# A change to a kernel

A Trainium2 kernel in Tile. Each change is traced through the code before it is run; then its result is given, and at the end why.

## The inputs

From the reference program:

~~~python
D_MODEL = 2048
BATCH = 1
SEQ = 256
DEPTH = 2
N_MIXERS = 2
N_A_LAYERS = (DEPTH + 1) // 2
N_B_LAYERS = DEPTH // 2
EPS = 1e-6
NEG = -1e30
A_HEAD_DIM = 128
A_HEADS_PER_GROUP = 4
A_PATTERNS = ((128, 1), (512, 4), (2048, 16))
A_N_GROUPS = len(A_PATTERNS)
A_HEADS = A_HEADS_PER_GROUP * A_N_GROUPS
A_QKV_W = A_HEADS * A_HEAD_DIM
A_OUT_W = A_HEADS_PER_GROUP * A_HEAD_DIM
QBLK = 128
CHUNK = 128
B_GROUPS = 12
B_GROUP_W = 128
B_W = B_GROUPS * B_GROUP_W
MEM_LEN = 256
MEM_HEADS = 4
MEM_HEAD_DIM = 128
MEM_W = MEM_HEADS * MEM_HEAD_DIM
A_IN = 3 * A_QKV_W + MEM_W
A_OUT_IN = A_OUT_W + MEM_W
B_IN = 2 * B_W + MEM_W
B_OUT_IN = B_W + MEM_W
FF = 5632
CONV_W = 3
kernel_name = "hybrid_dilated_sgu_memory_encoder"
_drawn_inputs = setup_inputs
def setup_inputs(seed: int = 0) -> dict:
    key = jax.random.key(seed)
    ks = jax.random.split(key, 20)
    def nrm(k, shape, scale):
        return jax.random.normal(k, shape, jnp.float32) * scale
    D = D_MODEL
    return {
        "x": nrm(ks[0], (BATCH, SEQ, D), 1.0),
        "mem": nrm(ks[1], (BATCH, MEM_LEN, D), 1.0),
        "mix_norm_g": 1.0 + nrm(ks[2], (DEPTH, D), 0.02),
        "ffn_norm_g": 1.0 + nrm(ks[3], (DEPTH, D), 0.02),
        "mem_norm_g": 1.0 + nrm(ks[4], (DEPTH, D), 0.02),
        "w_mem_kv": nrm(ks[5], (DEPTH, D, 2 * MEM_W), D ** -0.5),
        "a_w_in": nrm(ks[6], (N_A_LAYERS, D, A_IN), D ** -0.5),
        "a_w_out": nrm(ks[7], (N_A_LAYERS, A_OUT_IN, D), A_OUT_IN ** -0.5),
        "b_w_in": nrm(ks[8], (N_B_LAYERS, D, B_IN), D ** -0.5),
        "b_v_norm_g": 1.0 + nrm(ks[9], (N_B_LAYERS, B_W), 0.02),
        "b_w_s": nrm(ks[10], (N_B_LAYERS, B_GROUPS, CHUNK, CHUNK), CHUNK ** -0.5),
        "b_s_bias": 1.0 + nrm(ks[11], (N_B_LAYERS, B_GROUPS, CHUNK), 0.02),
        "b_w_out": nrm(ks[12], (N_B_LAYERS, B_OUT_IN, D), B_OUT_IN ** -0.5),
        "ffn_w_up": nrm(ks[13], (DEPTH, D, 2 * FF), D ** -0.5),
        "ffn_conv_w": nrm(ks[14], (DEPTH, CONV_W, 2 * FF), CONV_W ** -0.5),
        "ffn_conv_b": nrm(ks[15], (DEPTH, 2 * FF), 0.02),
        "ffn_w_down": nrm(ks[16], (DEPTH, FF, D), FF ** -0.5),
        "final_norm_g": 1.0 + nrm(ks[17], (D,), 0.02),
    }
def setup_inputs(seed=0):
    import zlib
    import numpy as np
    out = dict(_drawn_inputs(seed))
    spreads = {}
    factors = {'mix_norm_g': 3.373,
     'mem_norm_g': 8.0,
     'b_v_norm_g': 27.246,
     'b_s_bias': 29.713,
     'final_norm_g': 7.958,
     'ffn_norm_g': 8.0,
     'ffn_conv_b': 8.0}
    for name, (base, spread) in spreads.items():
        noise = np.random.default_rng([zlib.crc32(name.encode()), seed]).standard_normal(out[name].shape)
        drawn = base * np.exp(spread * noise) if base else spread * noise
        out[name] = jnp.asarray(drawn.astype(out[name].dtype))
    for name, factor in factors.items():
        out[name] = (out[name] * factor).astype(out[name].dtype)
    return out
~~~

## The kernel

This version passes the check below. Parts that the changes do not touch are left out, as marked.

~~~python
from contextlib import ExitStack
from functools import partial
import concourse.bass as bass
import concourse.tile as tile
from concourse import mybir
from concourse._compat import with_exitstack
from concourse.masks import make_identity
F16 = mybir.dt.float16
F32 = mybir.dt.float32
I32 = mybir.dt.int32
AF = mybir.ActivationFunctionType
ALU = mybir.AluOpType
AX = mybir.AxisListType
P = 128
T = 256
D = 2048
KD = D // P
# ... lines 18 to 24 stand in the diff
NG = 3
BG = 12
E_SCALE = 128 ** -0.5
SLOPES = [2.0 ** (-8.0 * (i + 1) / 12) for i in range(12)]
DILATION = (1, 4, 16)
SIDE = (64, 64, 64)
SW = 64.0
S_CAT = (1.0, 0.25)
S_ACT = 0.125
# ... lines 34 to 39 stand in the diff
@with_exitstack
def trunk(ctx: ExitStack, tc: tile.TileContext, xT, memT, par, w, wsT, sbias, out):
    nc = tc.nc
# ... lines 43 to 59 stand in the diff
    km = pool.tile([P, NH, 2 * T], F16, name="km")
    vm = pool.tile([P, 2, 2, FG], F16, name="vm")
    qm = pool.tile([P, NH, 2 * T], F16, name="qm")
    pending = []
    fine = [0]
# ... lines 65 to 78 stand in the diff
            f = slice(n * KC * FG // loads, (n + 1) * KC * FG // loads)
            nc.sync.dma_start(out=raw[:, f], in_=src[:, f])
        for n in range(pieces):
# ... lines 82 to 113 stand in the diff
                for k in range(KC):
                    kk = c * KC + k
                    ah = act[:, kk, t * P:(t + 1) * P]
                    al = act[:, kk, T + t * P:T + (t + 1) * P]
                    PE.matmul(ps[t], ah, hi[:, k, :], start=(kk == 0), stop=False)
                    PE.matmul(ps[t], ah, lo[:, k, :], start=False, stop=False)
# ... lines 120 to 139 stand in the diff
        S.activation(s, mean, AF.Sqrt)
        V.reciprocal(dst, s)
        V.tensor_tensor(q, dst, dst, op=ALU.mult)
        V.scalar_tensor_tensor(q, q, -0.5, mean, op0=ALU.mult, op1=ALU.mult)
        V.scalar_tensor_tensor(dst, q, 1.5, dst, op0=ALU.add, op1=ALU.mult)
# ... lines 145 to 165 stand in the diff
                S.activation(self.sum4, src, AF.Square)
                return
            sq = mp.tile([P, KC, T], F32, name="sq4")
            S.activation(sq, src, AF.Square)
            V.tensor_tensor(self.sum4, self.sum4, sq, op=ALU.add)
            if c == KD // KC - 1:
                V.tensor_tensor(self.sum4[:, :2, :], self.sum4[:, :2, :], self.sum4[:, 2:, :], op=ALU.add)
                self.part, self.last = self.sum4[:, 0, :], [self.sum4[:, 1, :]]
        def rstd(self, r_tok, idle=False):
            if idle:
                keep_clock(WARM[1])
            ps = misc.tile([P, FG], F32, name="misc")
            parts = [self.part] + self.last
            for i, sq in enumerate(parts):
                for t in range(2):
                    PE.matmul(ps[:, t:t + 1], sq[:, t * P:(t + 1) * P], ones[:, :1], start=(i == t == 0), stop=(i == len(parts) - 1 and t == 1))
            if idle:
                keep_clock(WARM[2])
            mean = tmp.tile([P, 2], F32, name="mean")
            V.tensor_scalar(mean, ps[:, :2], 1.0 / D, EPS, op0=ALU.mult, op1=ALU.add)
            rsqrt(r_tok, mean, 2)
    def over_partitions(r_tok):
        dg = tmp.tile([P, 2, P], F32, name="dg", bufs=1)
        V.tensor_scalar(dg[:, 0, :], ident, r_tok[:, 0:1], None, op0=ALU.mult)
        S.activation(dg[:, 1, :], ident, AF.Copy, scale=r_tok[:, 1:2])
# ... lines 191 to 197 stand in the diff
        if idle:
            keep_clock(WARM[3])
        for k in range(KD):
            h = tmp.tile([P, T], F32, name="h")
            o, i, s = h, src[:, k, :], r
            if halves:
                o = h.rearrange("p (a t) -> p a t", a=2)
# ... lines 205 to 215 stand in the diff
    def products(out, pairs):
        pairs = [(a[i], b[j]) for a, b in pairs for i, j in ((0, 0), (0, 1), (1, 0))]
        for n, (a, b) in enumerate(pairs):
            PE.matmul(out, a, b, start=(n == 0), stop=(n == len(pairs) - 1))
    def softmax(dst, s, scale, n):
        m = tmp.tile([P, n], F32, name=f"sm_m{n}")
        l = tmp.tile([P, n], F32, name=f"sm_l{n}")
        r = tmp.tile([P, n], F32, name=f"sm_r{n}")
        e = s
        if n > 1:
            e = at[-1].tile([P, FG], F32, name="s").rearrange("p (n f) -> p n f", n=n)
        V.tensor_reduce(m, s, axis=AX.X, op=ALU.max)
# ... lines 228 to 236 left out
        ps = misc.tile([P, FG], F32, name="misc").bitcast(F16).rearrange("p (b t) -> p b t", b=8)
# ... lines 238 to 241 left out
    def mem_attention(cat, k0, scale):
        pf, pT = {}, {}
        def scores(h):
            ps = misc.tile([P, FG], F32, name="misc")
            for t in range(2):
                q = [qm[:, h, i * T + t * P:i * T + (t + 1) * P] for i in range(2)]
                k = [km[:, h, i * T:(i + 1) * T] for i in range(2)]
                products(ps[:, t * T:(t + 1) * T], [(q, k)])
            pf[h] = at[-1].tile([P, 2, 2, T], F16, name="pf")
            softmax(pf[h], ps.rearrange("p (t s) -> p t s", t=2), E_SCALE / (S_QKV * S_QKV), 2)
        def turn(h):
            pT[h] = transposed([pf[h][:, i, t, m * P:(m + 1) * P] for i in range(2) for m in range(2) for t in range(2)])
        def values(h):
            po = misc.tile([P, FG], F32, name="misc")
            products(po[:, :T], [([vm[:, m, i, h * P:(h + 1) * P] for i in range(2)],
                                  [pT[h][:, i * 4 + m * 2:i * 4 + m * 2 + 2, :].rearrange("p a t -> p (a t)")
                                   for i in range(2)]) for m in range(2)])
# ... lines 259 to 306 stand in the diff
            cat = mp.tile([P, 2 * NH, 2 * T], F16, name="cat")
            v = mp.tile([P, 2, 2, NH * NG * P], F16, name="v")
# ... lines 309 to 316 stand in the diff
                V.tensor_scalar(dist, dist, float(-T), None, op0=ALU.add)
                S.activation(dist, dist, AF.Abs)
                V.tensor_scalar(near, dist, float(SIDE[0]), NEG, op0=ALU.is_gt, op1=ALU.mult)
                for g in (1, 2):
                    V.tensor_scalar(dj, di[:, 1, :], DILATION[g] - 1, None, op0=ALU.bitwise_and)
                    V.tensor_scalar(comb[:, g - 1, :], dj, 0.0, NEG, op0=ALU.is_gt, op1=ALU.mult)
            def v_out(g):
                def f(t, ps):
                    c = slice(g * FG, (g + 1) * FG)
                    split_n(v[:, t, 0, c], v[:, t, 1, c], ps, S_QKV / SW)
# ... lines 327 to 347 stand in the diff
                                       (slice(4, 6), slice(1, 3), near[:, 1:3, :], 0)):
                        V.scalar_tensor_tensor(bias[h][:, o, :], dist[:, d, :], -SLOPES[g * NH + h], z,
                                               op0=ALU.mult, op1=ALU.add)
                ps = misc.tile([P, FG], F32, name="misc")
                b = 0
                while b < 4:
                    g, a = cols[t][b]
                    n = 2 if g == 0 else 1
                    q = [qk[h][:, g, i * T + t * P:i * T + (t + 1) * P] for i in range(2)]
                    k = [qk[h][:, NG + g, i * T + a * P:i * T + (a + n) * P] for i in range(2)]
                    products(ps[:, b * P:(b + n) * P], [(q, k)])
                    b += n
                s = mt.tile([P, FG], F32, name="s").unsqueeze(1)
                V.scalar_tensor_tensor(s[:, 0, :], ps, E_SCALE / (S_QKV * S_QKV),
                                       bias[h][:, 2 - 2 * t:6 - 2 * t, :].rearrange("p b t -> p (b t)"),
                                       op0=ALU.mult, op1=ALU.add)
                pf[h, t] = mt.tile([P, 2, 1, FG], F16, name="pf")
                softmax(pf[h, t], s, 1.0, 1)
            def turn(h, t):
                pT[h, t] = transposed([pf[h, t][:, i, 0, b * P:(b + 1) * P] for i in range(2) for b in range(4)])
            def values(h, t):
                if t == 0:
                    po[h] = misc.tile([P, FG], F32, name="misc")
                products(po[h][:, t * P:(t + 1) * P],
                         [([v[:, a, i, (h * NG + g) * P:(h * NG + g + 1) * P] for i in range(2)],
                           [pT[h, t][:, i * 4 + b, :] for i in range(2)]) for b, (g, a) in enumerate(cols[t])])
# ... lines 374 to 397 stand in the diff
            nc.sync.dma_start(out=ws, in_=wsT.rearrange("p g q -> p (g q)"))
            nc.sync.dma_start(out=sb, in_=sbias)
            split_n(wss[:, 0, :], wss[:, 1, :], ws, SW)
            V.tensor_scalar(bv, prm[:, C_BV:C_BV + BG], 1.0 / (SW * S_QKV), None, op0=ALU.mult)
            def v_out(g):
# ... lines 403 to 417 stand in the diff
                rsqrt(rs, ss, 2)
                V.tensor_scalar(rs, rs, S_QKV, None, op0=ALU.mult)
                for c in range(3):
# ... lines 421 to 495 stand in the diff
    norm_split(xs, x, C_FFN + KD, squares, idle=True)
    squares = Squares()
    ffn(1, squares)
    r_tok = tmp.tile([P, 2], F32, name="r_tok")
    squares.rstd(r_tok, True)
    r = over_partitions(r_tok)
    k = 0
    for n in (1, 3, 4, 4, 4):
        V.tensor_tensor(x[:, k:k + n, :], x[:, k:k + n, :], r.unsqueeze(1).to_broadcast([P, n, T]), op=ALU.mult)
        nc.sync.dma_start(out=out[:, k:k + n, :], in_=x[:, k:k + n, :])
        k += n
def kernel(**inputs):
    import numpy as np
    import concourse.bacc as bacc
    from concourse.bass_utils import run_bass_kernel_spmd as run
    a = {k: np.asarray(v) for k, v in inputs.items()}
    def blocks(m, kc=KC):
        k, f = m.shape
        fw = KC * FG // kc
        return np.ascontiguousarray(m.reshape(k // (kc * P), kc, P, f // fw, fw).transpose(3, 0, 2, 1, 4))
    def cols(v):
        return v.reshape(-1, P).T
    def rows_t(m):
# ... lines 519 to 541 stand in the diff
    par += [cols(a["final_norm_g"]), cols(a["b_v_norm_g"][0])]
    par += [cols(a["ffn_conv_w"][i][q]) for i in range(2) for q in range(3)]
    par += [cols(a["ffn_conv_b"][i]) for i in range(2)]
    arrays["par"] = np.ascontiguousarray(np.concatenate(par, axis=1))
    arrays["wsT"] = np.ascontiguousarray(a["b_w_s"][0].transpose(2, 0, 1))
    arrays["sbias"] = np.ascontiguousarray(np.broadcast_to(a["b_s_bias"][0][None], (P, BG, P)))
    nc = bacc.Bacc("TRN2", target_bir_lowering=False, num_devices=1)
    ap = {n: nc.dram_tensor(n, v.shape, mybir.dt.from_np(v.dtype), kind="ExternalInput").ap()
          for n, v in arrays.items()}
    out = nc.dram_tensor("outT", (P, KD, T), F32, kind="ExternalOutput").ap()
# ... lines 552 to 557 left out
~~~

## The check

Each version is built for the chip and then run in the instruction-level simulator with its race detector on. The run must end, and the outputs must be finite and agree with the reference within bounds. A version can fail by a data race, a semaphore race, a deadlock, NaN or inf, wrong values, a read of memory that it has not written, or a refusal by the build. The simulator fills memory that was never written with NaN and refuses most reads of bytes that still belong to an earlier tile. Tile gives a tile its slot at its first write; tiles of one tag take their slots in the order in which the code first writes them, while other ready work may be reordered; a deadlock over slots is found when the kernel is built. The race detector takes semaphore waits and drains, with what follows from them, as order. Queue order serves between TensorE's matmuls and transposes, except in the row-tile case below; on another engine it does not order a compute instruction's write after an earlier compute instruction's read, whatever the distance. It also counts as data races, when nothing orders them, two engines on one PSUM bank and 32-partition quadrant, reads included; two matmuls from different row tiles of one tiling mode into one bank and quadrant; and two Pool instructions in which different Q7 cores both read or both write the same 16 partitions, the cores being counted from each operand's start partition. A wait on an engine's compute instruction covers its earlier compute instructions. Most reads of SBUF or PSUM bytes last written under another tensor's name are refused, padding included.

## Change 1, to the kernel above

~~~diff
--- before.py
+++ after.py
@@ -18,7 +18,9 @@
 FF = 5632
 FT = FF // P
 KC = 4
+KB = 8
 FG = 512
+PW = 2 * P
 EPS = 1e-6
 NEG = -1e30
 NH = 4
@@ -34,6 +36,10 @@
 S_QKV = 16.0
 S_P = 16384.0
 PIECES, FINE = 2, 8
+CX = 4096.0
+UP_FORM = (False, True)
+IN_FORM = (False, True)
+DOWN_K = 32
 WARM = (36, 32, 36, 24)
 C_MEM, C_MIX, C_FFN, C_FIN, C_BV, C_CW, C_CB = 0, 32, 64, 96, 112, 124, 124 + 528
 C_ALL = C_CB + 176
@@ -43,17 +49,19 @@
     V, S, PE = nc.vector, nc.scalar, nc.tensor
     pool = ctx.enter_context(tc.tile_pool(name="pool", bufs=1))
     wraw = ctx.enter_context(tc.tile_pool(name="wraw", bufs=3))
-    wsp = ctx.enter_context(tc.tile_pool(name="wsp", bufs=4))
+    wsp = ctx.enter_context(tc.tile_pool(name="wsp", bufs=3))
+    wsum = ctx.enter_context(tc.tile_pool(name="wsum", bufs=2))
     tmp = ctx.enter_context(tc.tile_pool(name="tmp", bufs=2))
-    acc = ctx.enter_context(tc.tile_pool(name="acc", bufs=5, space=bass.MemoryType.PSUM))
+    acc = ctx.enter_context(tc.tile_pool(name="acc", bufs=3, space=bass.MemoryType.PSUM))
+    accb = ctx.enter_context(tc.tile_pool(name="accb", bufs=2, space=bass.MemoryType.PSUM))
     misc = ctx.enter_context(tc.tile_pool(name="misc", bufs=3, space=bass.MemoryType.PSUM))
     x = pool.tile([P, KD, T], F32, name="x")
     xs = pool.tile([P, KD, 2 * T], F16, name="xs")
+    xu = pool.tile([P, KD, 2 * T], F16, name="xu")
     prm = pool.tile([P, C_ALL], F32, name="prm")
     ident = pool.tile([P, P], F32, name="ident")
     ident16 = pool.tile([P, P], F16, name="ident16")
     ones = pool.tile([P, P], F32, name="ones")
-    busy = pool.tile([P, P], F16, name="busy")
     rm = pool.tile([P, 2], F32, name="rm")
     rmb = pool.tile([P, T], F32, name="rmb")
     ms = pool.tile([P, KD, 2 * T], F16, name="ms")
@@ -65,14 +73,14 @@
     def step():
         if pending:
             pending.pop(0)()
-    def block(name, g, c, kc=KC, loads=1, beside=None):
+    def block_n(name, g, c, loads=1, beside=None):
         step()
         pieces = FINE if fine[0] > 0 else PIECES
         fine[0] -= 1
         raw = wraw.tile([P, KC * FG], F32, name="raw")
-        src = w[name][g, c].rearrange("p k f -> p (k f)")
         hi = wsp.tile([P, KC * FG], F16, name="whi")
         lo = wsp.tile([P, KC * FG], F16, name="wlo")
+        src = w[name][g, c].rearrange("p k f -> p (k f)")
         for n in range(loads):
             if beside is not None:
                 beside(n)
@@ -82,32 +90,109 @@
             f = slice(n * KC * FG // pieces, (n + 1) * KC * FG // pieces)
             S.activation(hi[:, f], raw[:, f], AF.Copy, scale=SW)
             V.scalar_tensor_tensor(lo[:, f], raw[:, f], SW, hi[:, f], op0=ALU.mult, op1=ALU.subtract)
-        return hi.rearrange("p (k f) -> p k f", k=kc), lo.rearrange("p (k f) -> p k f", k=kc)
-    def project_t(name, g, act, nk, evac, kc=KC, before=None, loads=1, beside=None):
-        nj = KC * FG // kc // P
-        ps = [acc.tile([P, 2 * T], F32, name="acc") for _ in range(nj)]
-        for c in range(nk // kc):
+        return hi.rearrange("p (k f) -> p k f", k=KC), lo.rearrange("p (k f) -> p k f", k=KC)
+    def block_t(name, g, k0, kc, form):
+        step()
+        pieces = FINE if fine[0] > 0 else PIECES
+        fine[0] -= 1
+        raw = wraw.tile([P, KC * FG], F32, name="raw")
+        hi = wsp.tile([P, KC * FG], F16, name="whi")
+        lo = wsp.tile([P, KC * FG], F16, name="wlo")
+        n = 2 * kc * P
+        src = w[name][g, k0 * P * PW:(k0 + kc) * P * PW].rearrange("(p x) -> p x", p=P)
+        rows = [z[:, :n].rearrange("p (j f) -> p j f", j=2) for z in (raw, hi, lo)]
+        nc.sync.dma_start(out=raw[:, :n], in_=src)
+        tiles = [z[:, :n].rearrange("p (j k f) -> p j k f", j=2, k=kc) for z in (hi, lo)]
+        if not form:
+            for i in range(pieces):
+                f = slice(i * kc * P // pieces, (i + 1) * kc * P // pieces)
+                r, h, l = (z[:, :, f] for z in rows)
+                S.activation(h, r, AF.Copy, scale=SW)
+                V.scalar_tensor_tensor(l, r, SW, h, op0=ALU.mult, op1=ALU.subtract)
+            return tiles
+        r, h, l = rows
+        s2 = wsum.tile([P, KB * P], F16, name="ws2")
+        s41 = wsum.tile([P, KC * FG], F16, name="ws41")
+        S.activation(hi[:, :n], raw[:, :n], AF.Copy, scale=SW)
+        S.activation(raw[:, :n], raw[:, :n], AF.Copy, scale=SW * CX)
+        V.scalar_tensor_tensor(l[:, 0, :], h[:, 0, :], -CX, r[:, 0, :], op0=ALU.mult, op1=ALU.add)
+        V.scalar_tensor_tensor(l[:, 1, :], h[:, 1, :], -1.0 - CX, r[:, 1, :], op0=ALU.mult, op1=ALU.add)
+        V.tensor_tensor(s2[:, :n // 2], l[:, 1, :], l[:, 0, :], op=ALU.subtract)
+        V.tensor_tensor(s41[:, :n].rearrange("p (j f) -> p j f", j=2), h,
+                        s2[:, :n // 2].unsqueeze(1).to_broadcast([P, 2, n // 2]), op=ALU.add)
+        return tiles + [s2[:, :n // 2].rearrange("p (k f) -> p k f", k=kc),
+                        s41[:, :n].rearrange("p (j k f) -> p j k f", j=2, k=kc)]
+    def project_t(name, g, act, nk, evac, sums=None, form=0, before=None):
+        a = acc.tile([P, FG], F32, name="acc")
+        b = accb.tile([P, FG], F32, name="accb") if form else None
+        done = [0, 0]
+        blocks = [(k0, min(KB, nk - k0)) for k0 in range(0, nk, KB)]
+        last = [blocks[-1][0] + blocks[-1][1], min(form, nk)]
+        def mm(bank, at, n, weights, moving, stop=False):
+            PE.matmul((a, b)[bank][:, at:at + n], weights, moving, start=done[bank] == 0, stop=stop)
+            done[bank] = 1
+        for c, (k0, kc) in enumerate(blocks):
             if before is not None:
                 before(c)
-            hi, lo = block(name, g, c, kc, *((loads, beside) if c == 0 else ()))
-            for j in range(nj):
-                if 2 * j == nj:
+            parts = block_t(name, g, k0, kc, k0 < form)
+            hi, lo = parts[:2]
+            end = k0 + kc == nk
+            if k0 < form:
+                s2, s41 = parts[2:]
+                for k in range(kc):
+                    mm(0, 0, T, hi[:, 0, k, :], act(k0 + k)[:, :T])
+                    mm(0, 0, P, hi[:, 0, k, :], act(k0 + k)[:, T:T + P])
+                step()
+                for k in range(kc):
+                    mm(0, T, T, hi[:, 1, k, :], act(k0 + k)[:, :T])
+                    mm(0, T, P, hi[:, 1, k, :], sums(k0 + k)[:, 3 * P:])
+                stop = k0 + kc == last[1]
+                for k in range(kc):
+                    mm(1, 0, P, lo[:, 0, k, :], act(k0 + k)[:, :P])
+                for k in range(kc):
+                    mm(1, P, P, lo[:, 1, k, :], sums(k0 + k)[:, 2 * P:3 * P])
+                for k in range(kc):
+                    mm(1, 3 * P, P, s2[:, k, :], sums(k0 + k)[:, P:2 * P])
+                for k in range(kc):
+                    mm(1, 2 * P, P, s41[:, 1, k, :], sums(k0 + k)[:, :P], stop=stop and k == kc - 1)
+                for k in range(kc):
+                    mm(0, P, P, s41[:, 0, k, :], act(k0 + k)[:, T + P:], stop=end and k == kc - 1)
+                continue
+            for j in range(2):
+                if j == 1:
                     step()
-                f = slice(j * P, (j + 1) * P)
-                for k in range(kc):
-                    kk = c * kc + k
-                    PE.matmul(ps[j], hi[:, k, f], act[:, kk, :], start=(kk == 0), stop=False)
-                for k in range(kc):
-                    kk = c * kc + k
-                    PE.matmul(ps[j][:, T:], lo[:, k, f], act[:, kk, :T], start=False, stop=(kk == nk - 1))
-        for j in range(nj):
-            evac(j, ps[j])
-    def project_n(name, g, act, nk, evac, before=None):
+                for k in range(kc):
+                    mm(0, j * T, T, hi[:, j, k, :], act(k0 + k)[:, :T])
+                    mm(0, j * T, T, hi[:, j, k, :], act(k0 + k)[:, T:])
+                for k in range(kc):
+                    mm(0, j * T, T, lo[:, j, k, :], act(k0 + k)[:, :T], stop=end and j == 1 and k == kc - 1)
+        if not form:
+            evac(g, a.rearrange("p (j t) -> p j t", j=2))
+            return
+        r = tmp.tile([P, FG], F32, name="wr", bufs=1)
+        q = tmp.tile([P, 3 * P], F32, name="wq", bufs=1)
+        S.activation(r[:, :P], b[:, :P], AF.Copy, scale=1.0 / CX)
+        S.activation(q, b[:, P:], AF.Copy, scale=1.0 / CX)
+        v = q[:, 2 * P:]
+        V.tensor_tensor(v, v, r[:, :P], op=ALU.add)
+        V.tensor_tensor(r[:, P:3 * P].rearrange("p (a t) -> p a t", a=2), q[:, :2 * P].rearrange("p (a t) -> p a t", a=2),
+                        v.unsqueeze(1).to_broadcast([P, 2, P]), op=ALU.add)
+        V.tensor_tensor(r[:, 3 * P:], r[:, P:2 * P], q[:, P:2 * P], op=ALU.add)
+        V.tensor_tensor(r, a, r, op=ALU.add)
+        evac(g, r.rearrange("p (j t) -> p j t", j=2))
+    def form_sums(d, a):
+        a1, a2, l1, l2 = (a[:, :, i * P:(i + 1) * P] for i in range(4))
+        s1, s2, s3, s4 = (d[:, :, i * P:(i + 1) * P] for i in range(4))
+        V.scalar_tensor_tensor(s1, l2, CX, a2, op0=ALU.mult, op1=ALU.add)
+        V.tensor_tensor(s2, a1, s1, op=ALU.subtract)
+        V.tensor_tensor(s3, a2, a1, op=ALU.subtract)
+        V.scalar_tensor_tensor(s4, s2, 1.0 / CX, l1, op0=ALU.mult, op1=ALU.add)
+    def project_n(name, g, act, nk, evac, before=None, loads=1, beside=None):
         ps = [acc.tile([P, FG], F32, name="acc") for _ in range(2)]
         for c in range(nk // KC):
             if before is not None:
                 before(c)
-            hi, lo = block(name, g, c)
+            hi, lo = block_n(name, g, c, *((loads, beside) if c == 0 else ()))
             for t in range(2):
                 if t == 1:
                     step()
@@ -120,20 +205,14 @@
                     PE.matmul(ps[t], al, hi[:, k, :], start=False, stop=(kk == nk - 1))
         for t in range(2):
             evac(t, ps[t])
-    def join(dst, ps):
-        b = tmp.tile([P, T], F32, name="jb")
-        S.activation(b, ps[:, T:], AF.Copy)
-        V.tensor_tensor(dst, ps[:, :T], b, op=ALU.add)
     def split(dst, src, scale):
         S.activation(dst[:, :, :T], src, AF.Copy, scale=scale)
-        V.scalar_tensor_tensor(dst[:, :, T:], src, scale, dst[:, :, :T], op0=ALU.mult, op1=ALU.subtract)
+        V.scalar_tensor_tensor(dst[:, :, T:2 * T], src, scale, dst[:, :, :T], op0=ALU.mult, op1=ALU.subtract)
     def split_n(hi, lo, src, scale):
         S.activation(hi, src, AF.Copy, scale=scale)
         V.scalar_tensor_tensor(lo, src, scale, hi, op0=ALU.mult, op1=ALU.subtract)
-    def join_split(dst, ps):
-        a = tmp.tile([P, T], F32, name="ja")
-        join(a, ps)
-        split_n(dst[:, :T], dst[:, T:], a, S_QKV / SW)
+    def split_pair(dst, src):
+        split_n(dst[:, :, :T], dst[:, :, T:], src, S_QKV / SW)
     def rsqrt(dst, mean, n):
         s = tmp.tile([P, n], F32, name=f"rq_s{n}", bufs=1)
         q = tmp.tile([P, n], F32, name=f"rq_q{n}", bufs=1)
@@ -145,21 +224,21 @@
     def keep_clock(n):
         ps = misc.tile([P, FG], F32, name="misc")
         for _ in range(n):
-            PE.matmul(ps[:, :P], busy, busy, start=True, stop=True)
+            PE.matmul(ps[:, :P], ident16, ident16, start=True, stop=True)
     class Squares:
-        def add(self, k, src):
-            if k == 0:
-                self.part = tmp.tile([P, T], F32, name="part", bufs=1)
-                self.last = [tmp.tile([P, T], F32, name="sqlast") for _ in range(2)]
-                S.activation(self.part, src, AF.Square)
-            elif k >= KD - 2:
-                S.activation(self.last[k - KD + 2], src, AF.Square)
+        def add(self, g, src):
+            if g == 0:
+                self.sum2 = tmp.tile([P, 2, T], F32, name="part", bufs=1)
+                S.activation(self.sum2, src, AF.Square)
             else:
-                sq = tmp.tile([P, T], F32, name="sq")
+                sq = tmp.tile([P, 2, T], F32, name="sq", bufs=1)
                 S.activation(sq, src, AF.Square)
-                V.tensor_tensor(self.part, self.part, sq, op=ALU.add)
-            if k == 4:
-                S.activation(tmp.tile([P, 1], F32, name="warm"), self.part[:, :1], AF.Sqrt)
+                if g == KD // 2 - 1:
+                    self.part, self.last = self.sum2[:, 0, :], [self.sum2[:, 1, :], sq[:, 0, :], sq[:, 1, :]]
+                else:
+                    V.tensor_tensor(self.sum2, self.sum2, sq, op=ALU.add)
+            if g == 2:
+                S.activation(tmp.tile([P, 1], F32, name="warm"), self.sum2[:, 0, :1], AF.Sqrt)
         def add_chunk(self, c, src, mp):
             if c == 0:
                 self.sum4 = mp.tile([P, KC, T], F32, name="sum4", bufs=2)
@@ -191,7 +270,7 @@
         ps = misc.tile([P, FG], F32, name="misc")
         PE.matmul(ps[:, :T], ones, dg.rearrange("p a t -> p (a t)"), start=True, stop=True)
         return ps[:, :T]
-    def norm_split(dst, src, col, squares, halves=False, idle=False):
+    def norm_split(dst, src, col, squares, halves=False, idle=False, sums=True):
         r_tok = tmp.tile([P, 2], F32, name="r_tok")
         squares.rstd(r_tok, idle)
         r = over_partitions(r_tok)
@@ -205,11 +284,12 @@
                 i, s = (z.rearrange("p (t a) -> p a t", a=2) for z in (i, s))
             V.scalar_tensor_tensor(o, i, prm[:, col + k:col + k + 1], s, op0=ALU.mult, op1=ALU.mult)
             split(dst[:, k:k + 1, :], h.unsqueeze(1), 1.0)
-    def k_out(j, ps):
-        a = tmp.tile([P, T], F32, name="ja")
-        join(a, ps)
-        V.tensor_tensor(a, a, rmb, op=ALU.mult)
-        split_n(km[:, j, :T], km[:, j, T:], a, 1.0)
+            if sums and k % 4 == 3:
+                form_sums(xu[:, k - 3:k + 1, :], dst[:, k - 3:k + 1, :])
+    def k_out(g, src):
+        a = tmp.tile([P, 2, T], F32, name="ja", bufs=1)
+        V.tensor_tensor(a, src, rmb.unsqueeze(1).to_broadcast([P, 2, T]), op=ALU.mult)
+        split_n(km[:, 2 * g:2 * g + 2, :T], km[:, 2 * g:2 * g + 2, T:], a, 1.0)
     def v_out(t, ps):
         split_n(vm[:, t, 0, :], vm[:, t, 1, :], ps, rm[:, t:t + 1])
     at = []
@@ -259,48 +339,53 @@
             split(cat[:, k0 + h:k0 + h + 1, :], po[:, :T].unsqueeze(1), scale / (S_QKV * S_P))
         s, t, v = ([partial(f, h) for h in range(NH)] for f in (scores, turn, values))
         return [s[0], s[1], t[0], s[2], v[0], t[1], s[3], v[1], t[2], v[2], t[3], v[3]]
-    def residual(name, act, nk, scale, squares, halves=False, last=False):
-        def add_out(g):
-            def f(j, ps):
-                xx = x[:, g * 4 + j, :]
-                o, a, b = xx, ps[:, :T], ps[:, T:]
-                if halves:
-                    o = xx.rearrange("p (t a) -> p a t", a=2)
-                    a, b = (z.rearrange("p (a t) -> p a t", a=2) for z in (a, b))
-                V.scalar_tensor_tensor(o, a, scale, o, op0=ALU.mult, op1=ALU.add)
-                V.scalar_tensor_tensor(o, b, scale, o, op0=ALU.mult, op1=ALU.add)
-                squares.add(g * 4 + j, xx)
-                if last:
-                    S.activation(xx, xx, AF.Copy, scale=prm[:, C_FIN + g * 4 + j:C_FIN + g * 4 + j + 1])
-            return f
-        for g in range(4):
-            project_t(name, g, act, nk, add_out(g))
+    def residual(name, act, nk, scale, squares, halves=False, last=False, sums=None, form=0):
+        def add_out(g, src):
+            xx = x[:, 2 * g:2 * g + 2, :]
+            if halves:
+                for j in range(2):
+                    o = xx[:, j, :].rearrange("p (t a) -> p a t", a=2)
+                    V.scalar_tensor_tensor(o, src[:, j, :].rearrange("p (a t) -> p a t", a=2), scale, o, op0=ALU.mult, op1=ALU.add)
+            else:
+                V.scalar_tensor_tensor(xx, src, scale, xx, op0=ALU.mult, op1=ALU.add)
+            squares.add(g, xx)
+            if last:
+                for j in range(2):
+                    k = 2 * g + j
+                    S.activation(x[:, k, :], x[:, k, :], AF.Copy, scale=prm[:, C_FIN + k:C_FIN + k + 1])
+        for g in range(KD // 2):
+            project_t(name, g, act, nk, add_out, sums, form if g > 0 else 0)
+    xact, xsum = lambda k: xs[:, k, :], lambda k: xu[:, k, :]
     def ffn(i, squares):
         with tc.tile_pool(name=f"ffn{i}", bufs=1) as fp, tc.tile_pool(name=f"fft{i}", bufs=2) as ft:
             act = fp.tile([P, FT, 2 * T], F16, name="act")
-            for g in range(FF // FG):
+            for g in range(FT // 2):
                 gate = {}
                 for half in range(2):
-                    o = ft.tile([P, 4, T], F32, name=f"conv{half}")
+                    o = ft.tile([P, 2, T], F32, name=f"conv{half}", bufs=2 - half)
+                    o0 = ft.tile([P, 2, T], F32, name="conv0t", bufs=1)
                     gate[half] = o
-                    def conv(j, ps, half=half, o=o, g=g):
-                        a = ft.tile([P, T], F32, name="a")
-                        join(a, ps)
-                        f = half * FT + g * 4 + j
-                        cw = C_CW + i * 264 + f
-                        tap = [prm[:, cw + q * 88:cw + q * 88 + 1] for q in range(3)]
-                        cb = prm[:, C_CB + i * 88 + f:C_CB + i * 88 + f + 1]
-                        S.activation(o[:, j, :], a, AF.Identity, bias=cb, scale=tap[1])
-                        V.scalar_tensor_tensor(o[:, j, 1:], a[:, :T - 1], tap[0], o[:, j, 1:],
-                                               op0=ALU.mult, op1=ALU.add)
-                        V.scalar_tensor_tensor(o[:, j, :T - 1], a[:, 1:], tap[2], o[:, j, :T - 1],
-                                               op0=ALU.mult, op1=ALU.add)
-                    project_t(f"up{i}", 2 * g + half, xs, KD, conv)
+                    def conv(q, src, half=half, o=o, o0=o0, g=g):
+                        for j in range(2):
+                            f = half * FT + g * 2 + j
+                            cw = C_CW + i * 264 + f
+                            tap = [prm[:, cw + z * 88:cw + z * 88 + 1] for z in range(3)]
+                            cb = prm[:, C_CB + i * 88 + f:C_CB + i * 88 + f + 1]
+                            S.activation(o[:, j, :], src[:, j, :], AF.Identity, bias=cb, scale=tap[1])
+                            S.activation(o0[:, j, :], src[:, j, :], AF.Copy, scale=tap[0])
+                            V.scalar_tensor_tensor(o[:, j, :T - 1], src[:, j, 1:], tap[2], o[:, j, :T - 1],
+                                                   op0=ALU.mult, op1=ALU.add)
+                    project_t(f"up{i}", 2 * g + half, xact, KD, conv, xsum, KD if UP_FORM[half] else 0)
+                    V.tensor_tensor(o[:, :, 1:], o[:, :, 1:], o0[:, :, :T - 1], op=ALU.add)
                     if half == 0:
                         S.activation(o, o, AF.Gelu)
                 V.tensor_tensor(gate[0], gate[0], gate[1], op=ALU.mult)
-                split(act[:, g * 4:(g + 1) * 4, :], gate[0], S_ACT)
-            residual(f"down{i}", act, FT, 1.0 / (SW * S_ACT), squares, last=i == 1)
+                split(act[:, g * 2:(g + 1) * 2, :], gate[0], S_ACT)
+            room = lambda k, n=KB: (xs, xu)[k // KD][:, k % KD:k % KD + n, :]
+            for k in range(0, DOWN_K, KB):
+                form_sums(room(k), act[:, k:k + KB, :])
+            residual(f"down{i}", lambda k: act[:, k, :], FT, 1.0 / (SW * S_ACT), squares, last=i == 1,
+                     sums=lambda k: room(k, 1)[:, 0, :], form=DOWN_K)
     def mixer_a(later):
         with tc.tile_pool(name="ma", bufs=1) as mp, tc.tile_pool(name="mat", bufs=2) as mt:
             at.append(mt)
@@ -309,8 +394,8 @@
             dist = mp.tile([P, 3, P], F32, name="dist")
             near = mp.tile([P, 3, P], F32, name="near")
             comb = mp.tile([P, 2, P], F32, name="comb")
-            di = mp.tile([P, 3, P], I32, name="di")
             def masks():
+                di = mt.tile([P, FG], F32, name="s").bitcast(I32)[:, :3 * P].rearrange("p (a t) -> p a t", a=3)
                 dj = mt.tile([P, FG], F32, name="s").bitcast(I32)[:, :P]
                 nc.gpsimd.iota(di, pattern=[[-1, 3], [-2, P]], base=T + 1, channel_multiplier=2)
                 V.tensor_copy(dist, di)
@@ -327,21 +412,18 @@
                 return f
             pending.extend(mem_attention(cat, 0, S_CAT[0]) + [masks] + later)
             for g in range(3):
-                project_n("ain", 1 + g, xs, KD, v_out(g))
+                project_n("ainv", g, xs, KD, v_out(g))
             qk, bias = {}, {}
-            def qk_out(g):
-                def f(j, ps):
-                    n = g * 4 + j
-                    h, r = divmod(n, 2 * NG)
-                    if r == 0:
-                        qk[h] = mt.tile([P, 2 * NG, 2 * T], F16, name="qk")
-                    join_split(qk[h][:, r, :], ps)
-                return f
+            def qk_out(g, src):
+                h, r = divmod(2 * (g - 2), 2 * NG)
+                if r == 0:
+                    qk[h] = mt.tile([P, 2 * NG, 2 * T], F16, name="qk")
+                split_pair(qk[h][:, r:r + 2, :], src)
             cols = (((1, 0), (2, 0), (0, 0), (0, 1)), ((0, 0), (0, 1), (1, 1), (2, 1)))
             pf, pT, po = {}, {}, {}
             def scores(h, t):
                 if t == 0:
-                    bias[h] = mt.tile([P, 6, P], F32, name="bias")
+                    bias[h] = mt.tile([P, 6, P], F32, name="bias", bufs=1)
                     for o, d, z, g in ((slice(0, 2), slice(0, 2), near[:, 0:2, :], 0),
                                        (slice(2, 3), slice(1, 2), comb[:, 0:1, :], 1),
                                        (slice(3, 4), slice(1, 2), comb[:, 1:2, :], 2),
@@ -374,24 +456,24 @@
                 if t == 1:
                     split(cat[:, NH + h:NH + h + 1, :], po[h][:, :T].unsqueeze(1), S_CAT[0] / (S_QKV * S_P))
             done = 0
-            for g in range(6):
-                project_t("ain", 4 + g, xs, KD, qk_out(g))
-                while done < NH and (done + 1) * 2 * NG <= (g + 1) * 4:
+            for g in range(2 * NH * NG // 2):
+                project_t("ain", 2 + g, xact, KD, qk_out, xsum, KD if IN_FORM[g % 2] else 0)
+                while done < NH and (done + 1) * 2 * NG <= (g + 1) * 2:
                     first, mid, end = ([partial(f, done, t) for t in range(2)] for f in (scores, turn, values))
                     wait = [] if done == NH - 1 else [lambda: None]
                     pending.extend(first[:1] + wait + first[1:] + wait + mid[:1] + wait + mid[1:] + end)
                     done += 1
             fine[0] = 8
-            project_t("kvk", 0, ms, KD, k_out, kc=8)
+            project_t("kvk", 0, mact, KD, k_out)
             squares = Squares()
-            residual("aout", cat, 2 * NH, 1.0 / (SW * S_CAT[0]), squares, halves=True)
+            residual("aout", lambda k: cat[:, k, :], 2 * NH, 1.0 / (SW * S_CAT[0]), squares, halves=True)
             return squares
     def mixer_b():
         with tc.tile_pool(name="mb", bufs=1) as mp:
             cat = mp.tile([P, BG + NH, 2 * T], F16, name="cat")
             v = mp.tile([P, 2, BG * P], F32, name="v")
-            vs = mp.tile([P, 2, 2, BG * P], F16, name="vs")
-            ws = mp.tile([P, BG * P], F32, name="ws")
+            vs = xu.rearrange("p k c -> p (k c)")[:, :4 * BG * P].rearrange("p (t i c) -> p t i c", t=2, i=2)
+            ws = wraw.tile([P, KC * FG], F32, name="raw")[:, :BG * P]
             wss = mp.tile([P, 2, BG * P], F16, name="wss")
             sb = mp.tile([P, BG, P], F32, name="sb")
             bv = mp.tile([P, BG], F32, name="bv")
@@ -403,15 +485,17 @@
                 def f(t, ps):
                     S.activation(v[:, t, g * FG:(g + 1) * FG], ps, AF.Gelu, scale=1.0 / SW)
                 return f
-            project_t("bin", 0, xs, KD, qm_out)
+            for g in range(2):
+                project_t("bin", g, xact, KD, qm_out)
             with tc.tile_pool(name="mbm", bufs=2) as mm:
                 at.append(mm)
                 pending.extend(mem_attention(cat, BG, S_CAT[1]))
                 for g in range(3):
-                    project_n("bin", 1 + g, xs, KD, v_out(g))
+                    project_n("binv", g, xs, KD, v_out(g))
             with tc.tile_pool(name="mbt", bufs=2) as mt:
                 ss = mt.tile([P, 2], F32, name="ss")
                 rs = mt.tile([P, 2], F32, name="rs")
+                ws = wraw.tile([P, KC * FG], F32, name="raw")[:, :BG * P]
                 for t in range(2):
                     S.activation(ws, v[:, t, :], AF.Square, accum_out=ss[:, t:t + 1])
                 V.tensor_scalar(ss, ss, 1.0 / (BG * P), EPS, op0=ALU.mult, op1=ALU.add)
@@ -421,75 +505,79 @@
                     for t in range(2):
                         f = slice(c * FG, (c + 1) * FG)
                         split_n(vs[:, t, 0, f], vs[:, t, 1, f], v[:, t, f], rs[:, t:t + 1])
-                for g in range(3):
-                    o = mt.tile([P, 4, T], F32, name="u")
-                    def u_out(j, ps, o=o, g=g):
-                        f = g * 4 + j
-                        a = mt.tile([P, T], F32, name="ua")
-                        join(a, ps)
-                        S.activation(o[:, j, :], a, AF.Gelu, scale=1.0 / SW)
+                for g in range(BG // 2):
+                    o = mt.tile([P, 2, T], F32, name="u")
+                    def u_out(z, src, o=o, g=g):
+                        S.activation(o, src, AF.Gelu, scale=1.0 / SW)
                         pm = misc.tile([P, FG], F32, name="misc")
-                        ff = slice(f * P, (f + 1) * P)
-                        for c in range(2):
-                            products(pm[:, c * P:(c + 1) * P], [([vs[:, c, i, ff] for i in range(2)], [wss[:, i, ff] for i in range(2)])])
-                        mx = mt.tile([P, 2, P], F32, name="mx")
-                        V.scalar_tensor_tensor(mx, pm[:, :T].rearrange("p (c t) -> p c t", c=2),
-                                               bv[:, f:f + 1],
-                                               sb[:, f:f + 1, :].to_broadcast([P, 2, P]), op0=ALU.mult, op1=ALU.add)
-                        V.tensor_tensor(o[:, j, :], o[:, j, :], mx.rearrange("p c t -> p (c t)"), op=ALU.mult)
-                    project_t("bin", 4 + g, xs, KD, u_out)
-                    split(cat[:, g * 4:(g + 1) * 4, :], o, S_CAT[1])
+                        for j in range(2):
+                            ff = slice((2 * g + j) * P, (2 * g + j + 1) * P)
+                            for c in range(2):
+                                products(pm[:, j * T + c * P:j * T + (c + 1) * P], [([vs[:, c, i, ff] for i in range(2)], [wss[:, i, ff] for i in range(2)])])
+                        mx = mt.tile([P, 2, T], F32, name="mx")
+                        for j in range(2):
+                            f = 2 * g + j
+                            V.scalar_tensor_tensor(mx[:, j, :].rearrange("p (c t) -> p c t", c=2), pm[:, j * T:(j + 1) * T].rearrange("p (c t) -> p c t", c=2),
+                                                   bv[:, f:f + 1],
+                                                   sb[:, f:f + 1, :].to_broadcast([P, 2, P]), op0=ALU.mult, op1=ALU.add)
+                        V.tensor_tensor(o, o, mx, op=ALU.mult)
+                    project_t("bin", 2 + g, xact, KD, u_out)
+                    split(cat[:, g * 2:(g + 1) * 2, :], o, S_CAT[1])
                 squares = Squares()
-                residual("bout", cat, BG + NH, 1.0 / (SW * S_CAT[1]), squares)
+                residual("bout", lambda k: cat[:, k, :], BG + NH, 1.0 / (SW * S_CAT[1]), squares)
                 return squares
     make_identity(nc, ident)
     V.tensor_copy(ident16, ident)
     V.memset(ones, 1.0)
     S.activation(tmp.tile([P, 1], F32, name="warm"), ones[:, :1], AF.Sqrt)
-    V.memset(busy, 1.0)
     keep_clock(WARM[0])
-    def qm_out(j, ps):
-        join_split(qm[:, j, :], ps)
-    with tc.tile_pool(name="mem", bufs=1) as mpool:
-        mraw = mpool.tile([P, KD, T], F32, name="mraw")
-        with tc.tile_pool(name="sums", bufs=1) as sums:
-            nc.sync.dma_start(out=prm[:, :C_CW], in_=par[:, :C_CW])
-            msq, xsq = Squares(), Squares()
-            fine[0] = 12
-            def mem_in(c, a, b):
-                nc.sync.dma_start(out=mraw[:, a:b, :], in_=memT[:, a:b, :])
-                for k in range(a, b):
-                    split_n(ms[:, k, :T], ms[:, k, T:], mraw[:, k, :], prm[:, C_MEM + k:C_MEM + k + 1])
-                if b % KC == 0:
-                    msq.add_chunk(c, mraw[:, c * KC:b, :], sums)
-            def x_in(c):
-                nc.sync.dma_start(out=x[:, c * 4:(c + 1) * 4, :], in_=xT[:, c * 4:(c + 1) * 4, :])
-                xsq.add_chunk(c, x[:, c * 4:(c + 1) * 4, :], sums)
-                if c == 3:
-                    norm_split(xs, x, C_MIX, xsq, halves=True)
-            def mem_ahead(c):
-                if c > 0:
-                    mem_in(c, c * KC, (c + 1) * KC)
-                if c == 3:
-                    msq.rstd(rm)
-                    V.tensor_scalar(rm, rm, S_QKV / SW, None, op0=ALU.mult)
-                    S.activation(rmb, over_partitions(rm), AF.Copy)
-            project_t("kv0", 0, ms, KD, k_out, before=mem_ahead, loads=4, beside=lambda n: mem_in(0, n, n + 1))
-            project_n("kv0", 1, ms, KD, v_out, before=x_in)
-            nc.sync.dma_start(out=prm[:, C_CW:], in_=par[:, C_CW:])
-            project_t("ain", 0, xs, KD, qm_out)
-            V.tensor_scalar(prm[:, C_CW:C_CB], prm[:, C_CW:C_CB], 1.0 / SW, None, op0=ALU.mult)
-        def mem_again(c):
-            for k in range(c * KC, (c + 1) * KC):
-                split_n(ms[:, k, :T], ms[:, k, T:], mraw[:, k, :], prm[:, C_MEM + KD + k:C_MEM + KD + k + 1])
-        squares = mixer_a([partial(mem_again, c) for c in range(4)])
+    mact = lambda k: ms[:, k, :]
+    def qm_out(g, src):
+        split_pair(qm[:, 2 * g:2 * g + 2, :], src)
+    with tc.tile_pool(name="sums", bufs=1) as sums:
+        mraw = sums.tile([P, KD, T], F32, name="mraw")
+        nc.sync.dma_start(out=prm[:, :C_CW], in_=par[:, :C_CW])
+        msq, xsq = Squares(), Squares()
+        fine[0] = 12
+        def mem_in(c, a, b):
+            nc.sync.dma_start(out=mraw[:, a:b, :], in_=memT[:, a:b, :])
+            for k in range(a, b):
+                split_n(ms[:, k, :T], ms[:, k, T:], mraw[:, k, :], prm[:, C_MEM + k:C_MEM + k + 1])
+            if b % KC == 0:
+                msq.add_chunk(c, mraw[:, c * KC:b, :], sums)
+        def x_in(c):
+            nc.sync.dma_start(out=x[:, c * 4:(c + 1) * 4, :], in_=xT[:, c * 4:(c + 1) * 4, :])
+            xsq.add_chunk(c, x[:, c * 4:(c + 1) * 4, :], sums)
+            if c == 3:
+                norm_split(xs, x, C_MIX, xsq, halves=True)
+        def mem_ahead(c):
+            if c > 0:
+                mem_in(c, c * KC, (c + 1) * KC)
+            if c == 3:
+                msq.rstd(rm)
+                V.tensor_scalar(rm, rm, S_QKV / SW, None, op0=ALU.mult)
+                S.activation(rmb, over_partitions(rm), AF.Copy)
+        project_n("kv0v", 0, ms, KD, v_out, before=mem_ahead, loads=4, beside=lambda n: mem_in(0, n, n + 1))
+        for g in range(2):
+            project_t("kv0k", g, mact, KD, k_out, before=lambda c, g=g: x_in(2 * g + c))
+        nc.sync.dma_start(out=prm[:, C_CW:], in_=par[:, C_CW:])
+        for g in range(2):
+            project_t("ain", g, xact, KD, qm_out, xsum, KD if IN_FORM[g % 2] else 0)
+        V.tensor_scalar(prm[:, C_CW:C_CB], prm[:, C_CW:C_CB], 1.0 / SW, None, op0=ALU.mult)
+    def mem_again(c):
+        again = wraw.tile([P, KC * FG], F32, name="raw").rearrange("p (k t) -> p k t", k=KB)
+        nc.sync.dma_start(out=again, in_=memT[:, c * KB:(c + 1) * KB, :])
+        for n in range(KB):
+            k = c * KB + n
+            split_n(ms[:, k, :T], ms[:, k, T:], again[:, n, :], prm[:, C_MEM + KD + k:C_MEM + KD + k + 1])
+    squares = mixer_a([partial(mem_again, c) for c in range(2)])
     fine[0] = 8
     norm_split(xs, x, C_FFN, squares)
-    project_t("kvk", 1, ms, KD, lambda j, ps: k_out(2 + j, ps), kc=8)
+    project_t("kvk", 1, mact, KD, k_out)
     squares = Squares()
     ffn(0, squares)
     fine[0] = 8
-    norm_split(xs, x, C_MIX + KD, squares)
+    norm_split(xs, x, C_MIX + KD, squares, sums=False)
     project_n("kvv", 0, ms, KD, v_out)
     squares = mixer_b()
     fine[0] = 8
@@ -519,23 +607,32 @@
         return np.ascontiguousarray(m.T.reshape(KD, P, T).transpose(1, 0, 2))
     def take(m, parts):
         return np.concatenate([m[:, s:e] for s, e in parts], axis=1)
-    win = a["a_w_in"][0]
+    def pairs(m):
+        k, f = m.shape
+        parts = []
+        for k0 in range(0, k, KB * P):
+            b = m[k0:k0 + KB * P].reshape(-1, P, f // PW, 2, P).transpose(2, 1, 3, 0, 4)
+            parts.append(b.reshape(f // PW, -1))
+        return np.ascontiguousarray(np.concatenate(parts, axis=1))
+    win, bin_, kv = a["a_w_in"][0], a["b_w_in"][0], a["w_mem_kv"]
     hd = lambda which, g, h: (which * 1536 + (g * NH + h) * P, which * 1536 + (g * NH + h + 1) * P)
     order = [(4608, 5120)]
-    order += [hd(2, g, h) for h in range(NH) for g in range(NG)]
     for h in range(NH):
         order += [hd(0, g, h) for g in range(NG)] + [hd(1, g, h) for g in range(NG)]
-    arrays = {"w_ain": blocks(take(win, order))}
-    arrays["w_bin"] = blocks(take(a["b_w_in"][0], [(3072, 3584), (1536, 3072), (0, 1536)]))
-    arrays["w_aout"] = blocks(np.concatenate([a["a_w_out"][0][512:], a["a_w_out"][0][:512]]))
-    arrays["w_bout"] = blocks(a["b_w_out"][0])
-    up = [s for g in range(FF // FG) for s in ((g * FG, (g + 1) * FG), (FF + g * FG, FF + (g + 1) * FG))]
-    arrays["w_kv0"] = blocks(a["w_mem_kv"][0])
-    arrays["w_kvk"] = blocks(a["w_mem_kv"][1][:, :FG], kc=8)
-    arrays["w_kvv"] = blocks(a["w_mem_kv"][1][:, FG:])
+    arrays = {"w_ain": pairs(take(win, order))}
+    arrays["w_ainv"] = blocks(take(win, [hd(2, g, h) for h in range(NH) for g in range(NG)]))
+    arrays["w_bin"] = pairs(take(bin_, [(3072, 3584), (0, 1536)]))
+    arrays["w_binv"] = blocks(take(bin_, [(1536, 3072)]))
+    arrays["w_aout"] = pairs(np.concatenate([a["a_w_out"][0][512:], a["a_w_out"][0][:512]]))
+    arrays["w_bout"] = pairs(a["b_w_out"][0])
+    arrays["w_kv0k"] = pairs(kv[0][:, :FG])
+    arrays["w_kv0v"] = blocks(kv[0][:, FG:])
+    arrays["w_kvk"] = pairs(kv[1][:, :FG])
+    arrays["w_kvv"] = blocks(kv[1][:, FG:])
+    up = [s for g in range(FF // PW) for s in ((g * PW, (g + 1) * PW), (FF + g * PW, FF + (g + 1) * PW))]
     for i in range(2):
-        arrays[f"w_up{i}"] = blocks(take(a["ffn_w_up"][i], up))
-        arrays[f"w_down{i}"] = blocks(a["ffn_w_down"][i])
+        arrays[f"w_up{i}"] = pairs(take(a["ffn_w_up"][i], up))
+        arrays[f"w_down{i}"] = pairs(a["ffn_w_down"][i])
     arrays["xT"] = rows_t(a["x"][0])
     arrays["memT"] = rows_t(a["mem"][0])
     par = [cols(a[n][i]) for n in ("mem_norm_g", "mix_norm_g", "ffn_norm_g") for i in range(2)]
~~~

### Trace

1. The diff, hunk by hunk.
 - Constants: KB=8, PW=256, CX, UP_FORM, IN_FORM and DOWN_K=32 are added.
 - Pools: `wsp` 4 to 3, new `wsum` (2), `acc` 5 to 3, new `accb` (2), `misc` 3. New tile `xu`; `busy` goes.
 - `block` becomes `block_n` and `block_t`; `block_t` takes up to 8 k-tiles by 256 columns.
 - `project_t`: one bank `a` (plus `b` in the form), a seven-product correction, `form_sums`.
 - Helpers: the joins go; `Squares.add` takes pairs; `norm_split` fills `xu`; `k_out` takes pairs.
 - `residual`, `ffn`: eight pair groups; `xs` and `xu` hold sums for `down`.
 - `mixer_a`: `di` in tag "s", 12 pair projections, `bias` bufs=1, kvk and aout through the new `project_t`.
 - `mixer_b`: `vs` is a view of `xu`, `ws` a "raw" tile; pair loops.
 - Main: kv0 order, `mem_again` reloads through "raw". Host: `pairs` layout.

2. PSUM and start flags. acc 3 + accb 2 + misc 3 makes 8 banks of 2 KiB. `start=done[bank] == 0` marks only the first matmul in a bank. By the Trainium skill (PSUM page) that clears the bits of the whole bank, and later first writes to other columns overwrite. Bank 0 columns 0:256 start first, 256:512 find clear bits, and `s41[:, 0]` adds to 128:256. Bank 1's four column ranges behave the same way. Closed.

3. Is the algebra right? With L' = CX·lo and l' = CX·l: `lo` rows are L0' and L1'-H1, s2 = L1'-H1-L0', s41 = H0-H1+L1'-L0' and L1'-L0'. The sums are s1 = l2'+a2, s2 = a1-a2-l2', s3 = a2-a1, s4 = l1-l2+(a1-a2)/CX.
 Output (0,t2), times CX: with M = L1'-H1, (H0+M-L0')l2' + M(a2-a1) + (M-L0')(a1-a2-l2') + L0'a1 = H0 l2' + L0' a2. Right.
 (1,t1): H1(l1'-l2'+a1-a2) + (L1'-L0')(l2'+a2) + (L1'-L0'-H1)(a1-a2-l2') + L0'a1 = H1 l1' + L1' a1. Right.
 (1,t2): b1+b2+b3+b0 gives H1 l2' + L1' a2. Right. The fp16 rounding of these is divided by 4096, so the precision holds.

4. Weight layout. Host `transpose(2, 1, 3, 0, 4)` gives (g, p, j, k, 128), and blocks are joined at offset k0·128·256. The device slice `k0 * P * PW:(k0 + kc) * P * PW` with "(p x) -> p x", then "p (j k f)", agrees. For FT=44 the blocks are 8,8,8,8,8,4; the form ends at 32 and the last block uses n=1024. Closed.

5. Space in `ffn`, in bytes. pool 83,488; wraw 24,576; wsp 24,576; wsum 12,288; tmp about 13,376; act 45,056; fft 4,096+2,048+2,048. The sum is about 211,552 against about 212,800. `mixer_a` and `mixer_b` come to about 210,500 and 211,600, taking 4,096 for the partly unseen transposed tile. All fit, narrowly.

6. `room` in `ffn`: k 0..15 go to `xs`, 16..31 to `xu`, written after the last up projection in code order, so Tile waits for those reads. `vs` takes 6144 of the 8192 columns of `xu` and keeps that tensor's name. Closed.

7. Pending work is emitted only by `step()`. Per `project_t` block there are two: one in `block_t`, one at `if j == 1:` (or mid-form). Start of `mixer_a`: 12 + 1 + 2 = 15 items; three `project_n` give 3·4·2 = 24 steps. Drained. Head queue: after g=2 head 0 pushes 9 items; three projections give 3·2·2 = 12 steps. Drained, and likewise for heads 1 and 2.

8. Head 3: at g=11, `done == NH - 1` makes `wait = []`, so the items are scores 0, scores 1, turn 0, turn 1, values 0, values 1: six. Are all emitted before aout reads `cat`? Next is `project_t("kvk", 0, mact, KD, k_out)`, form 0, nk=16: two blocks, four steps. Two items remain: values(3,0) and values(3,1).

9. `residual("aout", lambda k: cat[:, k, :], 2 * NH, ...)`, g=0: nk=8, so `blocks` = [(0, 8)]. `block_t` steps once and emits values(3,0), which writes only `po[3]` columns 0:128. Then j=0 runs `for k in range(kc): mm(0, j * T, T, hi[:, j, k, :], act(k0 + k)[:, :T])` for k=0..7. k=7 reads `cat[:, 7, :]`. The sixth step stands at j == 1, after those reads. Only there does values(3,1) run `split(cat[:, NH + h:NH + h + 1, :], ...)` with NH+h = 7, the sole writer of that slice.

10. Did the earlier form have the same order? With kc=4 and nj=4, aout's first block read only k=0..3, and step 6 came at j=2 of that block; k=4..7 came in block c=1. The larger KB removed that distance. Nothing between kvk and aout drains `pending`: the lines are `fine[0] = 8`, the kvk call, `squares = Squares()` and the residual.

11. Could Tile put the write first? Its dependencies follow the traced order: the read precedes the write, so the later write waits for the read. No schedule supplies the data. `cat` is a bufs=1 tile of pool "ma", written so far in slices 0..6; slice 7 holds bytes never written, or those of the closed "sums" pool.

12. Remaining places. `mixer_b` queues 12 items against 24 steps in its three `project_n` calls, before bout, which is fine. In main, the queue is empty until `mixer_a`. `mem_again` runs at items 14 and 15, within the 24 steps and before kvk reads `ms`.

13. Forecast: the first aout projection reads `cat[:, 7, :]` before its only write, on every schedule. The algebra, banks and space close. The failure is a read of memory not yet written or still another tile's.

Verdict before the run: it reads memory that it has not written, or goes out of bounds (chance of passing: 4 in 100).

### Result

The version read memory that it had not written, or went out of bounds.

~~~text
RuntimeError: Attempt to read data for sbuf tensor cat_1125 (id: 98) accessed memory that's potentially conflicting with
  - mraw_140 (line 538, id: 20)
~~~

## Trying a fix

Steps 8 to 11 found this fault. The tensor `cat_1125` is `mixer_a`'s `cat`, whose unwritten `cat[:, 7, :]` still lies on `mraw_140` (id 20) of the closed "sums" pool. A repair must emit both remaining `values` items before aout; draining `pending` after kvk does so and leaves the projections alone.

~~~diff
--- before.py
+++ after.py
@@ -466,4 +466,6 @@
             fine[0] = 8
             project_t("kvk", 0, mact, KD, k_out)
+            while pending:
+                step()
             squares = Squares()
             residual("aout", lambda k: cat[:, k, :], 2 * NH, 1.0 / (SW * S_CAT[0]), squares, halves=True)
~~~

The loop emits values(3,0) and values(3,1) before aout is traced, so the only write of `cat[:, 7, :]` precedes its read and Tile orders the pair. No tile or pool is added; the one misc tile of `po[3]` merely comes earlier, so space stays as built. `mixer_b` drains 12 items in 24 steps and needs no such loop. The remaining risk is a fault in the later `ffn` or `mixer_b` code that the stop hid; the algebra and layouts there agree on a recount, so a pass is likely. Chance of passing: 86 in 100.

The patched version passed the check.

With the queue emptied before aout, the check finds neither the first failing read nor a later fault; the patched version was not run on a chip. The patch cures the fault: the write of `cat[:, 7, :]` now stands before its reads. It gives up placing the last two items in the traced order inside aout, the second of them between its matmuls. A repair need not emit them before all of aout, as the try says: before the first matmul that reads `cat[:, 7, :]` is enough.

## Why change 1 failed

Tile orders a read after a write only where the write was traced first, so each queued item must leave `pending` before code that reads its output.

Before the change seven items were queued: the eight steps of the last `ain` group left one of head 2's nine. The kvk call took four, aout's first block two more, and the seventh step opened the second block, ahead of its read of k=7.

On a chip. A chip would feed leftover bytes to `aout` too (not run).

The trace in hindsight. Steps 8 and 9 decided it: six items, four steps, and a read of k=7 ahead of the sixth step. Step 11 named the closed "sums" pool as a possible owner, and the message bears that out.

Step 10 takes "step 6" as the step that matters in the earlier form too. The queue there held seven items, so that step emitted values(3, 0), and the `split` came only with the step that opened block c=1; the conclusion about k=7 stands. Step 1's "eight pair groups" fits `residual` only, because `ffn` runs `range(FT // 2)`, 22 groups.

Step 3 is inexact where it says "The fp16 rounding of these is divided by 4096", because the epilogue divides only bank `b`. `s4` goes through `mm(0, T, P, hi[:, 1, k, :], sums(k0 + k)[:, 3 * P:])` into bank `a`, which the epilogue does not scale by 1/CX. Its rounding stays small because the value itself is already small, with `1.0 / CX` applied before storage. `s41[:, 0, k, :]` also goes into bank `a`; its rounding is multiplied by the small low half `act(k0 + k)[:, T + P:]`. The patched version passed with this algebra unchanged.

Step 5's totals for the mixers rest on a transposed tile left out of the print; the build accepted them.

To carry over. When a change alters the number or the places of the calls that drain a queue of deferred work, or moves the reads of its outputs, recount the drain calls against the queued items, and check that each item is emitted before the first read of what it writes.
